# A change to a kernel

A Trainium2 kernel in Tile. Each change is traced through the code before it is run; then its result is given, and at the end why.

## The inputs

From the reference program:

~~~python
D_MODEL = 1024
BATCH = 1
SEQ = 2048
DEPTH = 1
DEC_BATCH = 1
DEC_SEQ = 2048
PAST_LEN = 128
HEAD_DIM = 64
N_HEADS = 8
N_KV_HEADS = 2
Q_PER_KV = N_HEADS // N_KV_HEADS
ATTN_WIDTH = N_HEADS * HEAD_DIM
KV_WIDTH = N_KV_HEADS * HEAD_DIM
N_FGROUPS = 8
FGROUP_DIM = 64
F_WIDTH = N_FGROUPS * FGROUP_DIM
MIX_WIDTH = ATTN_WIDTH + F_WIDTH
IN_WIDTH = ATTN_WIDTH + 2 * KV_WIDTH + ATTN_WIDTH + F_WIDTH + F_WIDTH
PLE_DIM = 256
GRID_W = 64
Q_BLOCK = 128
ROPE_THETA = 10000.0
EPS = 1e-6
kernel_name = "hybrid_gqa_fnet_encoder"
_drawn_inputs = setup_inputs
def setup_inputs(seed: int = 0) -> dict:
    key = jax.random.key(seed)
    ks = jax.random.split(key, 16)
    f32 = jnp.float32
    nrm = lambda k, shape, s: jax.random.normal(k, shape, f32) * s
    return {
        "x_prompt": nrm(ks[0], (BATCH, SEQ, D_MODEL), 1.0),
        "x_sample": nrm(ks[1], (DEC_BATCH, DEC_SEQ, D_MODEL), 1.0),
        "p_prompt": nrm(ks[2], (DEPTH, BATCH, SEQ, PLE_DIM), 1.0),
        "p_sample": nrm(ks[3], (DEPTH, DEC_BATCH, DEC_SEQ, PLE_DIM), 1.0),
        "g_norm": 1.0 + nrm(ks[4], (DEPTH, D_MODEL), 0.02),
        "w_in": nrm(ks[5], (DEPTH, D_MODEL, IN_WIDTH), D_MODEL ** -0.5),
        "g_q": 1.0 + nrm(ks[6], (DEPTH, HEAD_DIM), 0.02),
        "g_k": 1.0 + nrm(ks[7], (DEPTH, HEAD_DIM), 0.02),
        "w_fmix": nrm(ks[8], (DEPTH, N_FGROUPS, FGROUP_DIM, FGROUP_DIM), FGROUP_DIM ** -0.5),
        "w_out": nrm(ks[9], (DEPTH, MIX_WIDTH, D_MODEL), MIX_WIDTH ** -0.5),
        "g_ple": 1.0 + nrm(ks[10], (DEPTH, D_MODEL), 0.02),
        "w_ple_gate": nrm(ks[11], (DEPTH, D_MODEL, D_MODEL), D_MODEL ** -0.5),
        "w_ple": nrm(ks[12], (DEPTH, PLE_DIM, D_MODEL), PLE_DIM ** -0.5),
        "g_final": 1.0 + nrm(ks[13], (D_MODEL,), 0.02),
    }
def setup_inputs(seed=0):
    import zlib
    import numpy as np
    out = dict(_drawn_inputs(seed))
    spreads = {}
    factors = {'g_norm': 7.738,
     'g_q': 8.0,
     'g_k': 8.0,
     'g_ple': 64.0,
     'g_final': 7.503,
     'p_prompt': 2.987,
     'p_sample': 2.979,
     'w_ple_gate': 4.461,
     'w_ple': 2.982}
    for name, (base, spread) in spreads.items():
        noise = np.random.default_rng([zlib.crc32(name.encode()), seed]).standard_normal(out[name].shape)
        drawn = base * np.exp(spread * noise) if base else spread * noise
        out[name] = __import__('jax').numpy.asarray(drawn.astype(out[name].dtype))
    for name, factor in factors.items():
        out[name] = (out[name] * factor).astype(out[name].dtype)
    return out
~~~

## The kernel

This version passes the check below. Parts that the changes do not touch are left out, as marked.

~~~python
import math
from contextlib import ExitStack
import numpy as np
import concourse.bass as bass
import concourse.tile as tile
import concourse.bass_isa as bass_isa
from concourse import mybir
F32 = mybir.dt.float32
F16 = mybir.dt.float16
I32 = mybir.dt.int32
AF = mybir.ActivationFunctionType
ALU = mybir.AluOpType
AX = mybir.AxisListType
PSUM = bass.MemoryType.PSUM
SEQ = 2048
DM = 1024
NT = 16
HD = 64
EPS = 1e-6
U_SC = 2.0 ** 8
# ... lines 21 to 23 left out
K_ONE = 2.0 ** 12
CAP = 5.0
FILL = 755.0
AHEAD = 13
PVG = 4
NBF = 5
NW = 14
AH = 2
FP = 2
RATE = 1.15
# ... lines 34 to 36 left out
O4 = 6
# ... lines 38 to 42 left out
def token_order():
    p = np.arange(64)
    order = np.zeros((NT, 128), int)
# ... lines 46 to 55 left out
def shape_constants():
# ... lines 57 to 69 left out
    for v, t in enumerate((0, 8, 1)):
        r = (order[t] - t) // 16
        for g, ms in enumerate(groups):
            for i, m in enumerate(ms):
# ... lines 74 to 76 left out
    def spectrum(g, tok):
# ... lines 78 to 81 left out
        i, slot = (0, 1) if mm == 64 else (groups[g].index(mm), 0)
        for t in range(NT):
# ... lines 84 to 107 left out
    ident = np.eye(128)
    return dict(
# ... lines 110 to 114 left out
        c_ident=ident.astype(f),
    )
class Build:
    def __init__(self, ctx, tc, a, y):
        self.ctx, self.tc, self.nc = ctx, tc, tc.nc
        self.a, self.y = a, y
        nc = self.nc
        ep = ctx.enter_context
        self.const = ep(tc.tile_pool(name="const", bufs=1))
        self.st = ep(tc.tile_pool(name="st", bufs=2))
        self.psF = ep(tc.tile_pool(name="psF", bufs=3, space=PSUM))
# ... lines 126 to 131 stand in the diff
        self.qTd = [d(f"qTd{s}", (NT, 128, 8, 128), F16) for s in range(2)]
        self.kTd = [d(f"kTd{s}", (2, 128, NT // 2, 3, 128), F16) for s in range(2)]
        self.vd = [d(f"vd{s}", (2, 128, NT, 64), F32) for s in range(2)]
        self.gd = [d(f"gd{s}", (128, NT, 512), F32) for s in range(2)]
        self.gfd = [d(f"gfd{s}", (NT, 128, 512), F32) for s in range(2)]
        self.fod = [d(f"fod{s}", (NT, 128, 512), F32) for s in range(2)]
        self.agd = [d(f"agd{s}", (2, 512, SEQ), F32) for s in range(2)]
        self.bdd = d("bdd", (128, 2, 4, 128), F32)
        self.wd = {}
    def bank(self):
        self.nx += 1
        if self.psX is not None and self.nx % 8 < 5:
            return self.psX.tile([128, 512], F32, name="ps_x")
        return self.psF.tile([128, 512], F32, name="ps_f")
    def defer(self, fn, first=False):
        if self.dq is None:
            fn()
            return [-1]
        tk = [None]
        def go():
            fn()
            tk[0] = self.nflush
        (self.d1 if first else self.dq).append(go)
        return tk
    def defer_slow(self, fn):
        if self.dq is None:
# ... lines 158 to 160 left out
        def go():
            fn()
            tk[0] = self.nflush - 1
        self.slow.append(go)
        return tk
    def run_slow(self, n):
        for _ in range(min(n, len(self.slow))):
# ... lines 168 to 172 left out
    def flush(self):
        self.flush1()
        q, self.dq = self.dq, []
        for fn in q:
            fn()
        self.nflush += 1
    def after(self, ticket, more=0):
        while self.dq is not None and (ticket[0] is None or self.nflush <= ticket[0] + more):
            yield None
    def keep(self, name, shape, dt=F32):
        return self.const.tile(shape, dt, name=name, tag=name)
    def rsqrt(self, x, n, u="", e=None, st=None):
        st = st or self.st
        e = e or self.nc.vector
        tl = lambda m: st.tile([128, n], F32, name=f"rs{u}{n}_{m}", tag=f"rs{u}{n}_{m}", bufs=2)
        y, hx = tl("y"), tl("hx")
        e.tensor_scalar(out=y[:].bitcast(I32), in0=x.bitcast(I32), scalar1=-0.5, scalar2=float(0x5F3759DF),
                        op0=ALU.mult, op1=ALU.add)
        e.tensor_scalar(out=hx[:], in0=x, scalar1=-0.5, scalar2=None, op0=ALU.mult)
        for it in range(3):
            t, z = tl("t"), tl(f"z{it}")
            e.tensor_tensor(out=t[:], in0=y[:], in1=y[:], op=ALU.mult)
            e.tensor_tensor(out=t[:], in0=t[:], in1=hx[:], op=ALU.mult)
            c = 1.5 if it < 2 else 0.5
            w = z if it < 2 else tl("w")
            if e is self.nc.vector:
                e.scalar_tensor_tensor(out=w[:], in0=t[:], scalar=c, in1=y[:], op0=ALU.add, op1=ALU.mult)
            else:
                e.tensor_scalar(out=t[:], in0=t[:], scalar1=c, scalar2=None, op0=ALU.add)
                e.tensor_tensor(out=w[:], in0=t[:], in1=y[:], op=ALU.mult)
            if it == 2:
                e.tensor_tensor(out=z[:], in0=y[:], in1=w[:], op=ALU.add)
            y = z
        return y
    def pow2(self, name, m, exp):
        nc, st = self.nc, self.st
        mm = st.tile([128, 1], F32, name="p2_mm")
        nc.gpsimd.partition_all_reduce(mm[:], m, 128, bass_isa.ReduceOp.max)
        return self.pow2_all(name, mm, exp)
    def pow2_all(self, name, mm, exp):
        nc, st = self.nc, self.st
        p = st.tile([128, 1], F32, name="p2_p")
# ... lines 215 to 231 left out
    def weights(self, blocks, stage, ahead):
        nc, st = self.nc, self.st
        sl = {}
        def load(i):
            if i < 8 * len(blocks):
                _, src, cols, _, _ = blocks[i // 8]
# ... lines 238 to 242 left out
        for b, (name, src, cols, g, dest) in enumerate(blocks):
            mx = st.tile([128, 8], F32, name="w_mx")
# ... lines 245 to 248 left out
            if g is not None:
                m2 = st.tile([128, 8], F32, name="w_m2")
                nc.vector.tensor_tensor(out=m2[:], in0=mx[:], in1=g[:], op=ALU.mult)
                mx = m2
# ... lines 253 to 273 left out
    def weight_far(self, name, src, cols, g, pool):
        nc, st = self.nc, self.st
        sl, ahead, nk = {}, AH, src.shape[0] // 128
        def load(j):
            if j < 2 * nk:
                sl[j] = pool.tile([128, 512], F32, name="w_st", tag="w2k", bufs=self.nw2k)
# ... lines 280 to 283 left out
        mx = st.tile([128, 8], F32, name="w_mx")
# ... lines 285 to 317 left out
    def embed_rows(self, pool):
        nc, st = self.nc, self.st
# ... lines 320 to 354 left out
    def mm(self, ps, lhs, rhs, n=512, ks=8):
# ... lines 356 to 379 left out
        self.ident = self.keep("ident", [128, 128])
        nc.gpsimd.dma_start(self.ident[:], a["c_ident"])
    def setup2(self, tmp):
        nc, a, st = self.nc, self.a, self.st
# ... lines 384 to 401 left out
    def channel_map(self, pool):
# ... lines 403 to 409 left out
        for _ in range(4):
            yield
        for v in range(2):
            ps = self.bank()
# ... lines 414 to 419 left out
    def scales(self):
        st = self.st
# ... lines 422 to 453 left out
    def project(self, P, PU, W, early, wkv, wq, wga, bg, mid):
        nc, st = self.nc, self.st
        CH, NC = 2, NT // 2
# ... lines 457 to 460 left out
        X, SU, R, HL, U, Z, QN, T1, QS, VL, RT, PQ, PK, KD, KS = ({} for _ in range(15))
        stores, stores_next = [], []
        ok = lambda j: j is not None and 0 <= j < n
# ... lines 464 to 486 left out
        def newton(iq, iu, sq):
            ms = P.tile([128, 11 * CH], F32, name="n_ms", bufs=2)
            q, u = ms[:, :10 * CH].rearrange("p (t h) -> p t h", t=CH), ms[:, 10 * CH:]
            if sq is not None:
                ss = P.tile([128, CH, 10], F32, name="q_ss", bufs=2)
# ... lines 492 to 529 left out
        def mm_q(i, tt):
            PQ[i, tt] = self.bank()
            uc = U[i]
            self.drain(self.mm(PQ[i, tt][:], lambda b, k: uc[:, tt, b, k, :], lambda b, k: W["q"][:, b, k, :]))
        def mm_kv(i, tt):
            PK[i, tt] = self.bank()
            uc = U[i]
            self.drain(self.mm(PK[i, tt][:, :256], lambda b, k: uc[:, tt, b, k, :], lambda b, k: W["kv"][:, b, k, :],
                               256))
        def mm_tile(i, tt):
# ... lines 540 to 552 left out
            def late():
                nc.vector.tensor_reduce(out=self.vmax[s][:, t:t + 1], in_=pkv[:, 128:256], op=ALU.max, axis=AX.X,
                                        apply_absolute_value=True)
                stores_next.append(lambda: nc.sync.dma_start(
                    self.vd[s][:, :, t, :].rearrange("v p d -> p v d"), vs[:, tt]))
            VL[i, tt] = late
        def norm_q(i, rs):
# ... lines 560 to 565 left out
            for _, sl, nh, g in heads:
                nc.gpsimd.tensor_tensor(out=t1[:, :, sl, :], in0=qn[:, :, sl, :],
# ... lines 568 to 570 left out
        def rope_q(i):
# ... lines 572 to 574 left out
            for _, sl, nh, g in heads:
                for tt in range(CH):
                    gv = rt[:, g, tt, 64:128].rearrange("p (a b c) -> p a b c", a=2, b=2)
                    for b in range(2):
                        nc.vector.tensor_tensor(out=r5(t2[:, tt, sl, :])[:, :, :, b, :],
                                                in0=r5(qn[:, tt, sl, :])[:, :, :, 1 - b, :],
                                                in1=gv[:, :, b, :].unsqueeze(1).to_broadcast([128, nh, 2, 16]),
                                                op=ALU.mult)
            nc.gpsimd.tensor_tensor(out=t1[:], in0=t1[:], in1=t2[:], op=ALU.add)
# ... lines 584 to 589 left out
        def hi_q(i):
            t1 = T1[i]
            qs = P.tile([128, CH, 8, 2, 64], F16, name="qs", bufs=1)
            ks = P.tile([128, 2, 3, CH, 64], F16, name="ks", bufs=1)
            nc.scalar.activation(qs[:, :, :, 0, :], t1[:, :, 0:8, :], AF.Copy)
            for b, x in enumerate((t1[:, :, 8:10, :], KD[i][:])):
                nc.scalar.activation(ks[:, :, b].rearrange("p v t d -> p t v d"), x, AF.Copy)
            QS[i] = qs, ks
        def lo_q(i):
# ... lines 599 to 602 left out
            kv = lambda b: ks[:, :, b].rearrange("p v t d -> p t v d")
            KS[i] = P.tile([128, CH, 2, 64], F32, name="ksum", bufs=1)
            nc.vector.tensor_tensor(out=res[:], in0=res[:], in1=kv(1), op=ALU.subtract)
            nc.vector.tensor_copy(kv(2), res[:])
            nc.vector.tensor_tensor(out=res[:], in0=res[:], in1=kv(2), op=ALU.subtract)
            nc.vector.tensor_tensor(out=KS[i][:], in0=t1[:, :, 8:10, :], in1=res[:], op=ALU.subtract)
            nc.vector.tensor_tensor(out=qs[:, :, :, 1, :], in0=t1[:, :, 0:8, :], in1=qs[:, :, :, 0, :], op=ALU.subtract)
            for tt in range(CH):
                t = c * CH + tt
                qT = P.tile([128, 8, 128], F16, name="qT", bufs=2)
                nc.sync.dma_start_transpose(qT[:], qs[:, tt].rearrange("p h b d -> p (h b d)"))
                stores_next.append(lambda t=t, qT=qT: nc.sync.dma_start(self.qTd[s][t], qT[:]))
            kT = P.tile([128, 2, 3, 128], F16, name="kT", bufs=1)
            nc.sync.dma_start_transpose(kT[:].rearrange("p v y r -> p (v y) r"),
                                        ks[:].rearrange("p v y t d -> p (v y t d)"))
            stores_next.append(lambda: nc.sync.dma_start(self.kTd[s][:, :, c].rearrange("v p y r -> p v y r"), kT[:]))
        def sweep_part(us):
            while us > 0 and sweeps:
                try:
                    us -= next(sweeps[0])
                    if done:
# ... lines 624 to 629 stand in the diff
        def append(i):
            sweeps.append(self.sweep_chunk(*steps[i], U.pop(i), P, self.WF))
        def make_u(i, iq=None):
            sq = square_z(iq) if iq is not None else None
            rs = newton(iq, i, sq)
            hi_u(i)
            for tt in range(CH):
                lo_u(i, tt)
            if iq is not None:
                norm_q(iq, rs)
        def until(g, word):
            while next(g) != word:
                pass
        def iteration(i):
            nonlocal stores, stores_next
            if ok(i + 4):
                load_x(i + 4, 0)
            if ok(i - 1):
# ... lines 648 to 652 left out
            if ok(i + 3):
                sq_u(i + 3)
            sq = square_z(i - 1) if ok(i - 1) else None
            if ok(i - 1):
                VL.pop((i - 1, 1))()
            if ok(i - 3):
                lo_q(i - 3)
            if ok(i - 2):
                rope_q(i - 2)
            rs = None
            if ok(i - 1) or ok(i + 2):
                rs = newton(i - 1 if ok(i - 1) else None, i + 2 if ok(i + 2) else None, sq)
            if ok(i):
                mm_tile(i, 0)
            sweep_part(1000.0 if i < n else (10.0, 8.0, 7.0, 100.0)[i - n])
            if ok(i - 1):
                norm_q(i - 1, rs)
            if ok(i + 2):
# ... lines 671 to 673 left out
            if ok(i + 4):
                load_x(i + 4, 1)
            if ok(i - 2):
                hi_q(i - 2)
            if ok(i):
                VL.pop((i, 0))()
            if ok(i):
                mm_tile(i, 1)
                append(i)
            if i == n - 3:
# ... lines 684 to 689 stand in the diff
        for tt in range(CH):
            load_x(0, tt)
        until(wkv, "loaded")
        for _ in range(2):
            next(wq)
        sq_u(0)
        newton(None, 0, None)
        hi_u(0)
        for _ in range(3):
            next(wkv)
# ... lines 700 to 715 left out
        append(0)
# ... lines 717 to 737 left out
        next(bg)
        done.append(True)
        sweep_part(1000.0)
        append(1)
# ... lines 742 to 751 left out
    def sweep_chunk(self, s, c, uc, pool, W):
        yield from self.sweep_f(s, c, uc, pool, W)
        yield from self.sweep_ga(s, c, uc, pool, W)
    def sweep_f(self, s, c, uc, pool, W):
        nc = self.nc
        CH = 2
        w2k = lambda n, k=512: pool.tile([128, 512], F32, name=n, tag="w2k", bufs=self.nw2k)
        F = {}
        def first(tt):
            t = c * CH + tt
            pf = self.bank()
# ... lines 763 to 767 left out
        for tt in range(CH):
            ps = self.bank()
            yield from self.mm(ps[:], lambda b, k: uc[:, tt, b, k, :], lambda b, k: W["f"][:, b, k, :])
            F[tt] = w2k("ft")
            nc.scalar.activation(F[tt][:], ps[:], AF.Copy, scale=self.sc["inv_f"][:])
        for tt in range(CH):
            t = c * CH + tt
            ps = self.bank()
            yield from self.mm(ps[:], lambda b, k: uc[:, tt, b, k, :], lambda b, k: W["gf"][:, b, k, :])
            gt = w2k("gt")
            self.silu2(gt[:], ps[:], self.sc["h_gf"], w2k("th"),
                       lambda t=t, gt=gt: nc.gpsimd.dma_start(self.gfd[s][t], gt[:]))
            yield first(tt)
    def sweep_ga(self, s, c, uc, pool, W):
        nc = self.nc
        CH = 2
        w2k = lambda n, k=512: pool.tile([128, 512], F32, name=n, tag="w2k", bufs=self.nw2k)
        n = CH * 128
        for r in range(4):
            ps = self.bank()
            yield from self.mm(ps[:, :n], lambda b, k: W["ga"][:, b, k, r * 128:(r + 1) * 128],
                               lambda b, k: uc[:, :, b, k, :], n)
            gt = w2k("gat")
            def more(r=r, gt=gt):
                nc.vector.tensor_reduce(out=self.tmax[s][:, c * 4 + r:c * 4 + r + 1], in_=gt[:, :n], op=ALU.max,
                                        axis=AX.X, apply_absolute_value=True)
                nc.gpsimd.dma_start(self.agd[s][1, r * 128:(r + 1) * 128, c * n:(c + 1) * n], gt[:, :n])
            self.silu2(gt[:, :n], ps[:, :n], self.sc["h_ga"], w2k("th"), more)
    def silu2(self, out, z, half, th, then):
        nc = self.nc
        n = out.shape[-1]
        nc.scalar.activation(th[:, :n], z, AF.Tanh, scale=half[:])
        self.defer(lambda: nc.vector.scalar_tensor_tensor(out=out, in0=th[:, :n], scalar=1.0, in1=z,
                                                          op0=ALU.add, op1=ALU.mult), True)
        self.defer(then)
    def fourier2(self, s, pool, hook=lambda: None):
# ... lines 804 to 828 left out
        def step():
            for _ in range(-(-len(todo) // 4) if len(todo) > 4 else 1):
                if todo:
                    todo.pop(0)()
        def mix(t, fT, fx):
            fo = [w2k("fo") for _ in range(2)]
            for y in (1, 0):
                ps = self.bank()
                for r in range(4):
                    o = ps[:, r * 128:(r + 1) * 128]
                    x = fx if y else None
                    nc.tensor.matmul(o, fT[:, r, y, :], self.bd[:, y, r, :], start=True, stop=x is None)
                    if x is not None:
                        nc.tensor.matmul(o, x[:, r, :], self.bd[:, 0, r, :], start=False, stop=True)
                if y:
                    nc.scalar.activation(fo[1][:], ps[:], AF.Copy)
                    step()
                    yield 0.86
            def both():
                for y in range(2):
                    nc.vector.tensor_tensor(out=fo[y][:], in0=ps[:], in1=fo[1][:],
                                            op=ALU.subtract if y else ALU.add)
                    nc.gpsimd.tensor_tensor(out=fo[y][:], in0=fo[y][:], in1=GF.pop((t, y))[:], op=ALU.mult)
            def fin():
                for y in range(2):
                    nc.vector.tensor_reduce(out=self.fmax[s][:, 2 * t + y:2 * t + y + 1], in_=fo[y][:], op=ALU.max,
# ... lines 855 to 861 stand in the diff
        nc.sync.dma_start(cx[:], self.a["c_dft2x"])
        for t in range(FP):
            loads(t)
        while todo:
            todo.pop(0)()
        for _ in range(3):
            yield None
        prev = iter(())
        for t in range(8):
# ... lines 871 to 874 left out
            for i in range(2):
                ps = self.bank()
                for r in range(4):
                    nc.tensor.matmul(ps[:, r * 128:(r + 1) * 128], g[i][:, r * 128:(r + 1) * 128], c[:, i, :],
                                     start=True, stop=True)
                nc.scalar.activation(fT[:, :, :, 64 * i:64 * i + 64], ps[:].rearrange("p (r y d) -> p r y d", r=4, y=2),
# ... lines 881 to 884 left out
                u = next(prev, None)
                if u is not None:
                    yield u
            if t == 0:
                fx = pool.tile([128, 4, 128], F32, name="fx", bufs=1)
                ps = self.bank()
                for r in range(4):
                    nc.tensor.matmul(ps[:, r * 128:(r + 1) * 128], g[0][:, r * 128:(r + 1) * 128], cx[:],
                                     start=True, stop=True)
                nc.scalar.activation(fx[:], ps[:].rearrange("p (r d) -> p r d", r=4), AF.Copy,
                                     scale=self.sc["h_gf"][:])
# ... lines 896 to 902 stand in the diff
            a, b = [[(s, kv, t) for t in range(NT)] for kv in range(2)]
            head, tail = (a[:LAG], []) if s else ([], b[NT - LAG:])
            a, b = a[len(head):], b[:NT - len(tail)]
            mix = sorted([((i + 0.5) / len(a), 0, x) for i, x in enumerate(a)] +
                         [((i + 0.5) / len(b) + 1e-3, 1, x) for i, x in enumerate(b)])
            units += head + [x for _, _, x in mix] + tail
        return units
    def attention(self, kvp):
        nc, st = self.nc, self.st
        units = self.unit_order()
# ... lines 913 to 926 stand in the diff
            s, kv, t = units[u]
            q1, q2 = [(pool if u > 1 else kvp).tile([128, 4, 128], F16, name=f"q{b}" if u > 1 else f"q{b}_0",
                                                    bufs=3 if u > 1 else 2) for b in (1, 2)]
            src = self.qTd[s][t][:, 4 * kv:4 * kv + 4, :]
            for b, q in enumerate((q1, q2)):
                for y in range(2):
                    nc.sync.dma_start(q[64 * y:64 * y + 64], src[64 * b:64 * b + 64])
            Q[u] = q1, q2
        def scores(u, j):
            s, kv, t = units[u]
            P[u, j] = p = pool.tile([128, 2, 512], F32, name="p32", bufs=P32)
            k = kt[s, kv, j // 4]
            todo = [] if j else [(kone, MR.pop(u))]
            todo += [(k[:, j % 4, y], Q[u][b]) for y, b in ((1, 0), (1, 1), (2, 0))]
            if j == 0:
                S[u] = [self.psS.tile([128, 512], F32, name="ps_s") for e in range(2)]
            for i, (w, q) in enumerate(todo):
                for e in range(2):
                    sl = slice(64 * e, 64 * e + 64)
                    nc.tensor.matmul(S[u][e][:], w[sl], q[sl].rearrange("p h q -> p (h q)"), start=j == i == 0,
# ... lines 947 to 949 left out
            if j == 1:
                ACC[u] = pool.tile([128, 2, 512], F32, name="acc", bufs=2)
                nc.gpsimd.tensor_tensor(out=ACC[u][:], in0=P[u, 0][:], in1=p[:], op=ALU.add)
            elif j > 1:
                nc.gpsimd.tensor_tensor(out=ACC[u][:], in0=ACC[u][:], in1=p[:], op=ALU.add)
            if j == 7:
                nc.gpsimd.tensor_tensor(out=ACC[u][:, 0, :], in0=ACC[u][:, 0, :], in1=ACC[u][:, 1, :], op=ALU.add)
                del Q[u], S[u]
# ... lines 958 to 979 stand in the diff
            nc.scalar.activation(nms[u % 2][:].rearrange("p (e c) -> p e c", e=2)[:, :, 0:4],
                                 m[:].unsqueeze(1).to_broadcast([128, 2, 4]), AF.Copy, scale=-1.0 / K_ONE)
        def max_rows(u):
# ... lines 983 to 989 stand in the diff
            s, kv, t = units[u]
            if j0 == 0:
                O[u] = self.psO.tile([128, 512], F32, name="ps_o")
            o = O[u]
            for j in range(j0, j0 + PVG):
                p = P.pop((u, j))
                for e in range(2):
                    c = 2 * j + e
                    nc.tensor.matmul(o[64 * e:64 * e + 64, :], vt[s, kv, c // 8][:, c % 8, :], p[:, e, :],
                                     start=(j == 0), stop=(j == 7))
            if j0 + PVG == 8:
                if u == last[s, kv]:
                    for b in range(2):
                        del vt[s, kv, b]
                gather(u)
        def gather(u):
            o = O.pop(u)
            tb = pool.tile([128, 2, 128], F32, name="tb", bufs=1)
            at = pool.tile([128, 2, 128], F32, name="at", bufs=2)
# ... lines 1009 to 1013 left out
            def add():
                for e in range(2):
                    sl = slice(64 * e, 64 * e + 64)
                    nc.vector.scalar_tensor_tensor(out=at[sl], in0=ov[sl, e], scalar=self.sc["a_scale"][sl, :],
                                                   in1=tb[sl], op0=ALU.mult, op1=ALU.add)
            self.defer(lambda: self.defer(add))
        def sums(u):
            s, kv, t = units[u]
            acc, at = ACC.pop(u), AT.pop(u)
            av = acc[:, 0, :].rearrange("p (c e q) -> p e c q", e=2, q=128)
            ps = self.bank()
            for e in range(2):
                nc.tensor.matmul(ps[64 * e:64 * e + 64, 0:256], ones[:], av[:, e], start=True, stop=True)
            r, x = ps[:, 256:512], at[:].rearrange("p c q -> p (c q)")
            nc.vector.reciprocal(r, ps[:, 0:256])
            nc.vector.tensor_tensor(out=x, in0=x, in1=r, op=ALU.mult)
            def store():
                nc.sync.dma_start(self.agd[s][0, kv * 256:(kv + 1) * 256, t * 128:(t + 1) * 128].rearrange(
# ... lines 1032 to 1076 stand in the diff
        m = st.tile([128, 4], F32, name="mx4")
        nc.vector.tensor_reduce(out=m[:, 0:1], in_=self.tmax[s][:], op=ALU.max, axis=AX.X)
        nc.vector.tensor_reduce(out=m[:, 1:2], in_=self.vmax[s][:], op=ALU.max, axis=AX.X)
        nc.vector.tensor_reduce(out=m[:, 2:3], in_=self.fmax[s][:], op=ALU.max, axis=AX.X)
        mm = st.tile([128, 4], F32, name="mx4r")
        nc.gpsimd.partition_all_reduce(mm[:, 0:3], m[:, 0:3], 128, bass_isa.ReduceOp.max)
        return mm
    def mix_scale(self, s, mm):
        nc, st = self.nc, self.st
        b = st.tile([128, 1], F32, name="mxb")
# ... lines 1087 to 1092 left out
    def mix(self, s, out):
        sc = []
        yield from self.after(self.defer(lambda: sc.append(self.mix_max(s))), 1)
        yield from self.after(self.defer(lambda: out.append(self.mix_scale(s, sc[0]))))
    def outp(self, pool0, ow, open_pool):
        nc, st = self.nc, self.st
        N2 = 2 * NT
        yv = [self.y[s].rearrange("o (t r) d -> t (o r) d", t=NT) for s in range(2)]
        X, M, PT, HT, IN, TK, TM = ({} for _ in range(7))
        ok = lambda t: 0 <= t < N2
        def load(t):
            ag = pool0.tile([128, 3, 4, 128], F32, name="ag", bufs=1)
            IN[t] = ag
            d = self.agd[t // NT].rearrange("a (k p) c -> a p k c", p=128)[:, :, :, t % NT * 128:(t % NT + 1) * 128]
            return [
                lambda: nc.sync.dma_start(ag[:, 0], d[0]),
                lambda: nc.sync.dma_start(ag[:, 2], d[1]),
                lambda: nc.sync.dma_start(ag[:, 1].rearrange("p k q -> p (k q)"), self.fod[t // NT][t % NT]),
                *[lambda: None] * PAD,
                lambda: TM.update({t: self.defer(lambda: nc.gpsimd.tensor_tensor(
                    out=ag[:, 0], in0=ag[:, 0], in1=ag[:, 2], op=ALU.mult))}),
            ]
        def load_x(t):
            X[t] = pool.tile([128, DM], F32, name="h", bufs=4)
            nc.sync.dma_start(X[t][:], self.xrow(t // NT, t % NT))
        def split(t):
            ag = IN.pop(t)[:, 0:2].rearrange("p a k q -> p (a k) q")
            msc = mix[t // NT][0]
            mh = pool0.tile([128, 2, 8, 128], F16, name="mh", bufs=MB)
            fT = pool0.tile([128, 2, 4, 128], F16, name="mT", bufs=MB)
            M[t] = mh, fT
            nc.scalar.activation(mh[:, 0], ag, AF.Copy, scale=msc[:])
            turn = lambda b: nc.sync.dma_start_transpose(fT[:, b], mh[:, b, 4:8, :].rearrange("p k q -> p (k q)"))
            turn(0)
            def low():
                nc.vector.scalar_tensor_tensor(out=mh[:, 1], in0=ag, scalar=msc[:], in1=mh[:, 0],
                                               op0=ALU.mult, op1=ALU.subtract)
                turn(1)
            return self.defer_slow(low)
        def load_p(t):
            PT[t] = pool.tile([128, 4, 128], F16, name="pT", bufs=2)
            nc.sync.dma_start(PT[t][:], self.ptd[t])
        def out1(t, n):
            ps = self.bank()
            mh, fT = M[t]
            yield from self.mm(ps[:], lambda b, k: mh[:, b, k, :] if k < 4 else fT[:, b, k - 4, :], lambda b, k: ow[f"wo{n}"][b][:, k, :])
            x = X[t]
            TK[t] = self.defer(lambda: nc.vector.scalar_tensor_tensor(
                out=x[:, n * 512:(n + 1) * 512], in0=ps[:], scalar=mix[t // NT][1][n][:], in1=x[:, n * 512:(n + 1) * 512],
                op0=ALU.mult, op1=ALU.add), True)
        def out3(t, n):
            sl = slice(n * 512, (n + 1) * 512)
            ps = self.bank()
            yield from self.mm(ps[:], lambda b, k: HT[t][:, b, k, :], lambda b, k: ow[f"pg{n}"][b][:, k, :])
            th = pool.tile([128, 512], F32, name="th", bufs=1)
            nc.scalar.activation(th[:], ps[:], AF.Tanh, scale=self.sc[f"h_pg{n}"][:])
            pp = self.bank()
            for _ in self.mm(pp[:], lambda b, k: PT[t][:, 2 * b + k, :], lambda b, k: wp[n][:, b, k, :], ks=2):
                pass
            x, h = X[t], self.sc[f"p_wp{n}"][:, t:t + 1]
            def fin():
                nc.vector.scalar_tensor_tensor(out=pp[:], in0=th[:], scalar=1.0, in1=pp[:], op0=ALU.add, op1=ALU.mult)
                nc.vector.scalar_tensor_tensor(out=x[:, sl], in0=pp[:], scalar=h, in1=x[:, sl],
                                               op0=ALU.mult, op1=ALU.add)
            TK[t] = self.defer(fin)
            yield 1.28
        def square(t, u, ss):
            if u == 0:
                sq = pool.tile([128, 2, DM], F16, name="h_hl", bufs=1)[:, 0, :]
            else:
                sq = pool.tile([128, DM], F16, name="sq", bufs=1)[:]
# ... lines 1164 to 1180 stand in the diff
            HT[t] = hT = pool.tile([128, 2, 8, 128], F16, name="hT", bufs=2)
            x = X[t]
            nc.scalar.activation(hl[:, 0, :], x[:], AF.Copy, scale=q[:])
            nc.sync.dma_start_transpose(hT[:, 0, :, :], hl[:, 0, :])
            def fin():
                nc.vector.scalar_tensor_tensor(out=hl[:, 1, :], in0=x[:], scalar=q[:], in1=hl[:, 0, :],
                                               op0=ALU.mult, op1=ALU.subtract)
                nc.sync.dma_start_transpose(hT[:, 1, :, :], hl[:, 1, :])
            return self.defer_slow(fin)
        def ready(t):
            while not self.passed.issuperset((t // NT, kv, t % NT) for kv in range(2)):
                yield None
        def prep(t):
            yield from ready(t)
# ... lines 1195 to 1197 left out
            if t == NT // 2:
                yield from self.mix(1, mix)
            yield from self.after(TM.pop(t), 1)
            while MB == 1 and t - 1 in M:
                yield None
            tm.append(split(t))
        def along(g, pr):
            for us in g:
                next(pr, None)
                yield us
        mix = []
        yield from self.mix(0, mix)
        yield from ready(0)
        first = load(0)
        for f in first[:-1]:
            f()
        yield None
        first[-1]()
        yield from self.after(TM.pop(0))
        yield from self.after(split(0), 2)
        yield "go"
        pool = open_pool()
        (wp, gfin), later = self.out_consts(pool)
        load_x(0)
        t4, tm = [-1], []
        for t in range(N2 + 2):
            ss = st.tile([128, 2], F32, name="h_ss")
            if not (ok(t) and ok(t - 2)):
                nc.gpsimd.memset(ss[:], 1.0)
            pr = prep(t + 1) if ok(t + 1) else iter(())
            if ok(t):
                yield from along(out1(t, 0), pr)
            if ok(t - 2):
                yield from self.after(tf)
                square(t - 2, 1, ss)
            if ok(t):
                yield from along(out1(t, 1), pr)
                M.pop(t)
            if ok(t - 1):
                yield from self.after(tk)
            if ok(t):
                load_p(t)
            if ok(t - 1):
                yield from along(out3(t - 1, 0), pr)
            if ok(t):
# ... lines 1243 to 1253 stand in the diff
                tf = TK[t - 1]
            if t == 0:
                for _ in range(4):
                    yield None
            if ok(t):
                tk = out2(t, q)
            if ok(t + 1):
                yield from self.after(t3)
                load_x(t + 1)
                yield from pr
                yield from self.after(tm.pop())
    def drain(self, g):
        for _ in g:
            pass
    def interleave(self, att, fill, total, steps):
        budget, done, n, live = 0.0, 0.0, float(steps), True
        self.dq = []
        for share in att:
            if n > 0:
                budget += max(total - done - budget, 0.0) / n * share
                n -= share
            budget = min(budget, CAP)
            while budget > 0 and live:
                try:
                    us = next(fill)
                except StopIteration:
                    live = False
                    break
                if us is None:
                    break
                budget -= us
                done += us
        self.flush()
        self.flush()
        self.run_slow(99)
        self.dq = None
    def run(self):
        nc, tc, a = self.nc, self.tc, self.a
        w_in = a["w_in"][0]
        cols = dict(q=(0, 512), kv=(512, 768), ga=(768, 1280), f=(1280, 1792), gf=(1792, 2304))
        pool = lambda n, b=1, **k: tc.tile_pool(name=n, bufs=b, reuse_waits="tile", **k)
        w_stack = ExitStack()
        with pool("psA", 5, space=PSUM) as self.psX, pool("A", side="right") as A:
            with pool("A1", side="right") as A1:
                u_stack = ExitStack()
                AU = u_stack.enter_context(pool("AU", side="right"))
                def early():
                    u_stack.close()
                    KV = w_stack.enter_context(pool("kv"))
                    self.atts = self.attention(KV)
                    next(self.atts)
                W, self.WF = {}, {}
                block = lambda n, d: (n, w_in[:, cols[n][0]:cols[n][1]], cols[n][1] - cols[n][0], self.gn, d)
                for n in ("q", "kv"):
                    W[n] = A.tile([128, 2, 8, cols[n][1] - cols[n][0]], F16, name="wr_" + n)
# ... lines 1309 to 1326 left out
                def wtile(n):
                    def go():
                        self.WF[n] = WP.tile([128, 2, 8, 512], F16, name="w_" + n, tag="w16")
                        return self.WF[n]
                    return go
                wkv = self.weights([block("kv", lambda: W["kv"])], places([("qn", 1), ("t2", 1)], 4), 8)
# ... lines 1333 to 1337 left out
                def rest():
                    names = iter((self.scale_f, self.scale_gf, self.scale_ga))
                    for g in (self.weights([block(n, wtile(n)) for n in ("f", "gf")], stage, 8), wga):
                        for x in g:
                            if x == "split":
                                next(names)()
                            yield x
                    yield True
                    for n in range(2):
                        c = slice(n * 512, (n + 1) * 512)
                        yield from self.weight_far(f"wo{n}", a["w_out"][0][:, c], 512, None, A1)
                        yield from self.weight_far(f"pg{n}", a["w_ple_gate"][0][:, c], 512, self.gp, A1)
                        yield from self.weight_far(f"wp{n}", a["w_ple"][0][:, c], 512, None, A1)
                    yield from self.embed_rows(A1)
                    yield from self.channel_map(A1)
# ... lines 1353 to 1355 left out
        self.psX = None
        att_stack = ExitStack()
        WP1 = w_stack.enter_context(pool("wts1"))
        AP = att_stack.enter_context(pool("att"))
        self.psS = att_stack.enter_context(pool("psS", 2, space=PSUM))
        self.psM = att_stack.enter_context(pool("psM", 1, space=PSUM))
        self.psO = att_stack.enter_context(pool("psO", 1, space=PSUM))
        fill_stack = ExitStack()
        def att():
            yield self.atts.send(AP)
            yield from self.atts
        def fill():
            self.nw2k = NW
            C0 = fill_stack.enter_context(pool("C0", side="right"))
            with pool("B", side="right") as B:
                self.bd = B.tile([128, 2, 4, 128], F32, name="bd")
                nc.sync.dma_start(self.bd[:], self.bdd)
                ow = {}
                def wload(n, k, pool):
                    if k == 0:
                        w = pool.tile([128, 2, 8, 512], F16, name="w_" + n, tag="w16")
                        ow[n] = [w[:, b] for b in range(2)]
                    for b in range(2):
                        nc.sync.dma_start(ow[n][b][:, 2 * k:2 * k + 2, :], self.wd[n][:, b, 2 * k:2 * k + 2, :])
# ... lines 1380 to 1387 stand in the diff
                out, go = self.outp(C0, ow, lambda: fill_stack.enter_context(pool("C", side="right"))), None
                for us in self.fourier2(1, B, hook):
                    go = go or next(out)
                    yield us
                hook(16)
            while not go:
                yield None
                go = next(out)
# ... lines 1396 to 1402 stand in the diff
            self.drain(f)
        fill_stack.close()
        w_stack.close()
    def out_consts(self, pool):
        nc, a = self.nc, self.a
        wp = [pool.tile([128, 2, 2, 512], F16, name=f"wp{n}") for n in range(2)]
        gfin = pool.tile([128, DM], F32, name="gfin")
        return (wp, gfin), [lambda n=n: nc.sync.dma_start(wp[n][:], self.wd[f"wp{n}"]) for n in range(2)] + [
            lambda: nc.sync.dma_start(gfin[:], a["g_final"].rearrange("(o d) -> o d", o=1).to_broadcast([128, DM]))]
# ... lines 1412 to 1428 left out
def kernel(**inputs):
    import concourse.bacc as bacc
    from concourse.bass_utils import run_bass_kernel_spmd
# ... lines 1432 to 1437 left out
    outs = [nc.dram_tensor(f"out_{i}", (1, SEQ, DM), F32, kind="ExternalOutput").ap() for i in range(2)]
# ... lines 1439 to 1442 left out
~~~

## The check

Each version is built for the chip and then run in the instruction-level simulator with its race detector on. The run must end, and the outputs must be finite and agree with the reference within bounds. A version can fail by a data race, a semaphore race, a deadlock, NaN or inf, wrong values, a read of memory that it has not written, or a refusal by the build. The simulator fills memory that was never written with NaN and refuses most reads of bytes that still belong to an earlier tile. Tile gives a tile its slot at its first write; tiles of one tag take their slots in the order in which the code first writes them, while other ready work may be reordered; a deadlock over slots is found when the kernel is built. The race detector takes semaphore waits and drains, with what follows from them, as order. Queue order serves between TensorE's matmuls and transposes, except in the row-tile case below; on another engine it does not order a compute instruction's write after an earlier compute instruction's read, whatever the distance. It also counts as data races, when nothing orders them, two engines on one PSUM bank and 32-partition quadrant, reads included; two matmuls from different row tiles of one tiling mode into one bank and quadrant; and two Pool instructions in which different Q7 cores both read or both write the same 16 partitions, the cores being counted from each operand's start partition. A wait on an engine's compute instruction covers its earlier compute instructions. Most reads of SBUF or PSUM bytes last written under another tensor's name are refused, padding included.

## Change 1, to the kernel above

~~~diff
--- before.py
+++ after.py
@@ -126,6 +126,7 @@
         self.psX, self.nx = None, 0
         self.dq, self.d1, self.nflush, self.bg = None, [], 0, iter(())
         self.slow, self.passed, self.step = [], set(), 0
+        self.ahead = iter(())
         self.nw2k = 10
         self.sc = {}
         d = lambda n, s, t: nc.dram_tensor(n, s, t, kind="Internal").ap()
@@ -624,6 +625,8 @@
                         done.append(True)
                         if len(done) % NBF == 0:
                             next(bg, None)
+                        if len(done) % NBF == 2:
+                            next(self.ahead, None)
                 except StopIteration:
                     del sweeps[0]
         sweeps, done = [], []
@@ -684,6 +687,7 @@
                 early()
             if i == n + 3:
                 self.drain(bg)
+                self.drain(self.ahead)
                 for f in stores_next:
                     f()
                 del stores_next[:]
@@ -855,7 +859,7 @@
                                             axis=AX.X, apply_absolute_value=True)
                     tiles(nc.sync.dma_start, t, y, self.fod, fo[y], False)
             self.defer(both, True)
-            self.tick = self.defer(lambda: self.defer(fin))
+            self.tick = self.defer(lambda: self.defer(lambda: self.defer(lambda: self.defer(fin))))
             step()
             yield 0.86
         cx = pool.tile([128, 128], F32, name="c2x", bufs=1)
@@ -896,7 +900,7 @@
                 yield 0.86
             prev = mix(t, fT, fx)
         yield from prev
-        yield from self.after(self.tick, 1)
+        yield from self.after(self.tick, 3)
     def unit_order(self):
         units = []
         for s in range(2):
@@ -913,14 +917,14 @@
         n = len(units)
         last = {units[u][:2]: u for u in range(n)}
         kt, vt, Q, P, O, MX, ACC, AT, M4, S, MR = {}, {}, {}, {}, {}, {}, {}, {}, {}, {}, {}
-        def load_kv(s, kv, pool):
+        def load_kv(s, kv):
             for b in range(2):
-                k = pool.tile([128, 4, 3, 128], F16, name="k", bufs=2)
+                k = kvp.tile([128, 4, 3, 128], F16, name=f"k{kv}", bufs=2)
                 for h in range(2):
                     nc.sync.dma_start(k[:, 2 * h:2 * h + 2], self.kTd[s][kv][:, 4 * b + 2 * h:4 * b + 2 * h + 2])
                 kt[s, kv, b] = k
             for b in range(2):
-                v = pool.tile([128, 8, 64], F32, name="v", bufs=2)
+                v = kvp.tile([128, 8, 64], F32, name=f"v{kv}", bufs=2)
                 nc.sync.dma_start(v[:], self.vd[s][kv][:, 8 * b:8 * b + 8])
                 vt[s, kv, b] = v
         def load_q(u):
@@ -958,22 +962,30 @@
                 if u == last[s, kv]:
                     for b in range(2):
                         del kt[s, kv, b]
-        def maxima(u, k):
+        def maxima(u, k, first=False):
             s, kv, t = units[u]
             h, half = k // 2, k % 2
-            ps = self.psM.tile([128, 1024], F32, name="ps_m")
+            if first:
+                ps = [self.bank()[:] for _ in range(2)]
+            else:
+                pm = self.psM.tile([128, 1024], F32, name="ps_m")
+                ps = [pm[:, c * 512:(c + 1) * 512] for c in range(2)]
             for c in range(2):
                 sl = slice(64 * c, 64 * c + 64)
-                nc.tensor.matmul(ps[:, c * 512:(c + 1) * 512], Q[u][0][sl, h, :], kt[s, kv, half][sl, :, 0, :],
-                                 start=True, stop=True)
+                nc.tensor.matmul(ps[c], Q[u][0][sl, h, :], kt[s, kv, half][sl, :, 0, :], start=True, stop=True)
             if k == 0:
-                MX[u] = st.tile([128, 4, 2], F32, name="a_mx", bufs=2)
-            nc.vector.reduce_max(MX[u][:, h, half:half + 1], ps[:], axis=AX.X)
+                MX[u] = st.tile([128, 4, 2, 2 if first else 1], F32, name="a_mx", tag=f"a_mx{int(first)}", bufs=2)
+                if first:
+                    nc.gpsimd.memset(MX[u][:], -3e38)
+            if first:
+                yield
+            for c, x in enumerate(ps if first else [pm[:]]):
+                nc.vector.reduce_max(MX[u][:, h, half, c:c + 1], x, axis=AX.X)
             if k < 7:
                 return
             mx = MX.pop(u)
             m = st.tile([128, 4], F32, name="a_m4", bufs=2)
-            nc.vector.tensor_reduce(out=m[:], in_=mx[:], op=ALU.max, axis=AX.X)
+            nc.vector.tensor_reduce(out=m[:], in_=mx[:].rearrange("p h a b -> p h (a b)"), op=ALU.max, axis=AX.X)
             M4[u] = m
         def negate(u):
             m = M4.pop(u)
@@ -983,7 +995,7 @@
             nm = nms[u % 2]
             ps = self.bank()
             nc.tensor.matmul(ps[:, 0:128], nm[:], self.ident[:], start=True, stop=True)
-            MR[u] = mr = pool.tile([128, 4, 128], F16, name="mr", bufs=1)
+            MR[u] = mr = kvp.tile([128, 4, 128], F16, name="mr", bufs=1)
             nc.vector.tensor_tensor(out=mr[:], in0=ps[:, 0:128].unsqueeze(1).to_broadcast([128, 4, 128]),
                                     in1=own[:].unsqueeze(2).to_broadcast([128, 4, 128]), op=ALU.mult)
         def pv(u, j0):
@@ -1032,45 +1044,54 @@
                     "(c p) q -> p c q", p=128), at[:])
                 self.passed.add((s, kv, t))
             self.defer(store)
-        load_kv(0, 0, kvp)
-        for u in range(2):
-            load_q(u)
-        pool = yield 0.0
-        nms = [pool.tile([128, 128], F32, name=f"nm{i}", bufs=1) for i in range(2)]
+        for kv in range(2):
+            load_kv(0, kv)
+            load_q(kv)
+        nms = [kvp.tile([128, 128], F32, name=f"nm{i}", bufs=1) for i in range(2)]
         for x in nms:
             nc.gpsimd.memset(x[:], 0.0)
+        kone = kvp.tile([128, 128], F16, name="kone", bufs=1)
+        nc.gpsimd.memset(kone[:], K_ONE)
+        own = kvp.tile([128, 4], F32, name="own", bufs=1)
+        nc.gpsimd.tensor_tensor(out=own[:], in0=self.ident[:, 0:4], in1=self.ident[:, 64:68], op=ALU.add)
+        def lead(g):
+            v, k = divmod(g + AHEAD, 8)
+            if v < n:
+                yield from maxima(v, k, g < 0)
+            if k == 1 and 0 <= v - 1 < n:
+                negate(v - 1)
+        def turn(g):
+            v, k = divmod(g + 2, 8)
+            if k == 0 and 0 <= v < n:
+                max_rows(v)
+        def leads():
+            for g in range(-AHEAD, 0):
+                yield from lead(g)
+                yield
+                turn(g)
+        self.ahead = leads()
+        pool = yield 0.0
         ones = pool.tile([128, 64], F32, name="ones", bufs=1)
         nc.gpsimd.memset(ones[:], 1.0)
-        kone = pool.tile([128, 128], F16, name="kone", bufs=1)
-        nc.gpsimd.memset(kone[:], K_ONE)
-        own = pool.tile([128, 4], F32, name="own", bufs=1)
-        nc.gpsimd.tensor_tensor(out=own[:], in0=self.ident[:, 0:4], in1=self.ident[:, 64:68], op=ALU.add)
-        load_kv(0, 1, pool)
-        fresh = {last[0, kv]: (kv, p) for kv, p in enumerate((kvp, pool))}
-        for g in range(-AHEAD, 8 * n + 7):
+        fresh = {last[0, kv]: kv for kv in range(2)}
+        for g in range(8 * n + 7):
             self.step = g
             self.flush()
             u, j = g // 8, g % 8
             if j == 0 and 0 <= u and u + 2 < n:
                 load_q(u + 2)
             if j == 4 and u - 1 in fresh:
-                load_kv(1, *fresh[u - 1])
+                load_kv(1, fresh[u - 1])
             if 0 <= u < n:
                 scores(u, j)
-            v, k = divmod(g + AHEAD, 8)
-            if v < n:
-                maxima(v, k)
-            if k == 1 and 0 <= v - 1 < n:
-                negate(v - 1)
+            self.drain(lead(g))
             if j == 4 and 0 <= u - 1 < n:
                 sums(u - 1)
             heavy = (g - 1) % PVG == PVG - 1 and 0 <= g - 1 < 8 * n
             if heavy:
                 self.run_slow(2 if j == 0 else 1)
                 pv((g - 1) // 8, (g - 1) % 8 - PVG + 1)
-            v, k = divmod(g + 2, 8)
-            if k == 0 and 0 <= v < n:
-                max_rows(v)
+            turn(g)
             yield 0 if heavy else RATE if g >= 8 * n // 2 else 1 if g > FIRST else SLOW
     def mix_max(self, s):
         nc, st = self.nc, self.st
@@ -1164,17 +1185,21 @@
             nc.scalar.activation(sq, X[t][:], AF.Square, accum_out=ss[:, u:u + 1])
         def norm(ss):
             ms = st.tile([128, 2], F32, name="h_ms")
-            nc.gpsimd.tensor_scalar(out=ms[:], in0=ss[:], scalar1=1.0 / DM, scalar2=EPS, op0=ALU.mult, op1=ALU.add)
-            r = self.rsqrt(ms[:], 2, "h", nc.gpsimd)
+            e = nc.vector if self.dq is None else nc.gpsimd
+            e.tensor_scalar(out=ms[:], in0=ss[:], scalar1=1.0 / DM, scalar2=EPS, op0=ALU.mult, op1=ALU.add)
+            r = self.rsqrt(ms[:], 2, "h", e)
             q = st.tile([128, 1], F32, name="h_r")
-            nc.gpsimd.tensor_scalar(out=q[:], in0=r[:, 0:1], scalar1=U_SC, scalar2=None, op0=ALU.mult)
+            e.tensor_scalar(out=q[:], in0=r[:, 0:1], scalar1=U_SC, scalar2=None, op0=ALU.mult)
             return q, r
         def out4(t, r):
             x = X.pop(t)
             def fin():
-                nc.vector.scalar_tensor_tensor(out=x[:], in0=x[:], scalar=r[:, 1:2], in1=gfin[:],
-                                               op0=ALU.mult, op1=ALU.mult)
-                nc.gpsimd.dma_start(yv[t // NT][t % NT], x[:])
+                last = t == N2 - 1
+                for i in range(1 + last):
+                    sl = slice(512 * i, 512 * i + 512 if last else DM)
+                    nc.vector.scalar_tensor_tensor(out=x[:, sl], in0=x[:, sl], scalar=r[:, 1:2], in1=gfin[:, sl],
+                                                   op0=ALU.mult, op1=ALU.mult)
+                    (nc.sync if last else nc.gpsimd).dma_start(yv[t // NT][t % NT][:, sl], x[:, sl])
             return self.defer_slow(fin)
         def out2(t, q):
             hl = pool.tile([128, 2, DM], F16, name="h_hl", bufs=1)
@@ -1243,11 +1268,15 @@
                 yield from self.after(TK[t])
                 square(t, 0, ss)
             q, r = norm(ss)
-            t3 = t4
+            t3, tn, o4 = t4, [self.nflush], ok(t - 2)
             for i, us in enumerate(along(out3(t - 1, 1), pr) if ok(t - 1) else [0.0] * 8):
-                if i == O4 and ok(t - 2):
-                    t4 = out4(t - 2, r)
+                if o4 and i >= O4 and (self.dq is None or self.nflush > tn[0] + 3):
+                    t4, o4 = out4(t - 2, r), False
                 yield us
+            if self.dq is not None and ok(t - 1):
+                yield from self.after(tn, 3)
+            if o4:
+                t4 = out4(t - 2, r)
             if ok(t - 1):
                 PT.pop(t - 1)
                 HT.pop(t - 1)
@@ -1380,8 +1409,10 @@
                 wl = [lambda n=n, k=k, p=p: wload(n, k, p)
                       for n, p in (("wo0", WP), ("wo1", WP), ("pg0", WP1), ("pg1", WP)) for k in range(4)]
                 self.WF.clear()
+                calls = []
                 def hook(n=1):
-                    for _ in range(n):
+                    calls.append(n)
+                    for _ in range(n if n > 1 else len(calls) % 2):
                         if wl:
                             wl.pop(0)()
                 yield from self.fourier2(0, B, hook)
@@ -1396,7 +1427,7 @@
             yield from out
         with tc.manual_schedule(engines={_E.PE, _E.Activation, _E.DVE, _E.SP}):
             f = fill()
-            self.interleave(att(), f, FILL, 8 * 64 * (PVG - 1) // PVG * (1 + RATE) / 2 + AHEAD + 7 * RATE)
+            self.interleave(att(), f, FILL, 8 * 64 * (PVG - 1) // PVG * (1 + RATE) / 2 + 7 * RATE)
         self.step = 10 ** 9
         att_stack.close()
         with pool("psD", 5, space=PSUM) as self.psX:
~~~

### Trace

**Step 1. Hunks in order.**
- `__init__`: adds `self.ahead`, an empty iterator.
- `sweep_part`: advances `self.ahead` when `len(done) % 5 == 2`. At `i == n + 3` it is drained.
- `fourier2`: `fin` is deferred two flushes more, and the final wait becomes 3.
- `load_kv`: always `kvp`, tags `k0/k1/v0/v1`, two buffers each.
- `maxima`: becomes a generator. The `first` form uses two `bank()` tiles and a `[128,4,2,2]` maximum tile under its own tag.
- `max_rows`: `mr` moves to `kvp`.
- Attention setup: `nm*`, `kone`, `own`, kv 1 and 13 lead steps move before `yield 0.0`. The loop starts at 0.
- `norm`: VectorE when `dq is None`.
- `out4`: the last tile is split in two and stored from SP.
- `outp`: `out4` waits for four flushes.
- `hook`: acts on every other call.
- - `interleave`: `steps` loses `AHEAD`.

**Step 2. Do the lead steps cover the same work?** Old g = -13..-1 gives g+13 = 0..12: unit 0 with k 0..7, then unit 1 with k 0..4. In `leads()`, g = -4 gives v=1, k=1, so `negate(0)`. g = -2 makes `turn` call `max_rows(0)`. Both precede `scores(0,0)`, which pops `MR[0]`. In the loop, g=0 gives v=1, k=5; g=3 gives v=2, k=0, whose `Q[2]` is loaded at g=0; g=4 gives k=1, so `negate(1)`; g=6 calls `max_rows(1)`. `mr` has one buffer, and its second write follows the g=0 reads in the code. Nothing is lost if few sweep steps remain, because `self.drain(self.ahead)` finishes the generator.

**Step 3. Is the mixed maximum tile of unit 1 fully written?** k=0 is `first`, so the tile has four values per h and is memset to -3e38. k 0..4 write c=0 and 1. k 5..7 run with `first` false: `[pm[:]]` writes c=0 only, over both chunks. c=1 keeps -3e38, which is finite and loses every max. For unit 2 on, the last dimension is 1 and `h (a b)` gives two values. Each `reduce_max` output is `[128,1]`. No NaN arises here.

**Step 4. Names before definition.** `leads` runs after `nms`, `kone` and `own` exist. `pool` is unbound before `send(AP)`, but `load_q(0)` and `load_q(1)` pick `kvp`, and `mr` and `load_kv` no longer name `pool`. `own` reads `self.ident`, loaded during setup into the constant pool.

**Step 5. Does kv head 1 load before its data is stored?** The `kTd` store writes `[:, :, c]` for both v, and the `vd` store covers `"v p d"`. Head 0 was already loaded whole at this point, and the same DMAs write head 1, so those writes stand earlier in the code and Tile tracks the DRAM dependency.

**Step 6. PSUM in the lead.** The two matmuls use rows 0-63 and 64-127, which are different row tiles. Their outputs are two separate `bank()` tiles, and live tiles never share a bank. Each writes 512 fp32, one bank. The VectorE reduce reads one PSUM input. `bank()` cycles 5 `psX` and 3 `psF` slots, reuse coming 8 calls later. A held pair that crosses an iteration boundary sees two banks from `mm_tile(i,1)`, two from `mm_tile(i+1,0)`, one or two of the sweep, perhaps one of `bg`: up to about 7 counted with itself or slightly more. Could a ninth write wait on a reduce placed later? The reduce needs only its matmul, already issued, and it is on another engine. If this phase is list-scheduled it proceeds; whether it is manually ordered stands in left-out lines.

**Step 7. Slots of `k{kv}`.** s=1 loads run at j=4 with u-1 = `last[0,kv]`. `del kt` came at j=7 of that unit, `del vt` when `pv(.., 4)` ran at g = 8u. All readers are in the code by then. Lookahead into s=1 reaches v=u+2 around then, exactly as before, since g+13 is unchanged. Each head keeps two slots for its two halves.

**Step 8. Space.** `kvp` gains k 6144, v 4096, nm 1024, kone 256, mr 1024 and own: about 12.5 KB per partition during the end of `project`. `early()` first closes `AU`. The attention pool loses the same tiles, so that phase is about level. The size of `AU` is not printed, so the total cannot be formed.

**Step 9. `fin` four levels deep.** The outer function runs at flush N and sets the ticket to N; `fin` runs in flush N+3, after which `nflush` is N+4. `after(self.tick, 3)` waits while `nflush <= N+3`. That matches, so `mix_max` reads `fmax` only after every `fin`. The `fo` tiles live two flushes longer, under tag `w2k` with 14 slots if the `w2k` helper here is like the sweep's. SP runs in code order here, so a load that needs an `fo` slot whose store is not yet placed would lock. A tile pair costs about four 0.86 units, near two shares at 755/421 = 1.8 per share, so about one more pair (2 slots) is live. `loads` and its tags are left out, so the count stays open. This is a real exposure, not a shown fault.

**Step 10. Halved `hook`.** 16 loads; whatever is left is issued by `hook(16)`, where `n > 1` takes all. `out1` comes only after "go" and the fourier loop stops advancing `out` once `go` is set, so `ow` is complete.

**Step 11. `outp` timing.** `tn=[nflush]`; from `i >= O4` on, `out4` runs in the loop once `nflush > tn+3` or `dq` is None, else after `after(tn, 3)`. `o4` guarantees exactly one call. `after(t3)` still precedes `load_x(t+1)`: X for t+1, t, t-1 and t-2 makes 4, matching `bufs=4`. `r` of iteration t-1 is read by a function run by the end of iteration t, so two buffers hold. If attention ends mid-wait, `run_slow(99)` and `dq = None` release it.

**Step 12. `norm` and the split store.** VectorE takes the `scalar_tensor_tensor` branch of `rsqrt`, with SBUF operands, already used by the first phase. `out4` for t=31 covers columns 0-511 and 512-1023; other tiles use `slice(0, 1024)`. SP stores have no cast.

**Step 13. Weighing.** No certain fault is shown. The riskiest new access is the partly filled maximum tile of unit 1, closed by `nc.gpsimd.memset(MX[u][:], -3e38)`. What stays open is a slot lock over `fo` or lack of space in `kvp`, neither supported by printed lines. The forecast is a pass, with deadlock the next likeliest.

Verdict before the run: it passes the check (chance of passing: 71 in 100).

### Result

The version deadlocked.

~~~text
DeadlockException: Deadlock detected!
Tile ps_f_7412 (needed by I-7414, InstMatmult from kernel.py::975) is waiting for a slot of tag 'ps_f' (without tag= or offset=, a tile's tag is its name) of pool 'psF' (bufs=3); all of that tag's slots are held by ps_f_7296, ps_f_7390, ps_f_7411.
If the tiles on a line above must be live at the same time, raise bufs= for their tag or give some of them another tag.
  line 1470, in kernel: with tile.TileContext(nc) as tc:
~~~

## Trying a fix

I-7414 is the second matmul of a first-form `maxima` pair: `ps_f_7411` and `ps_f_7412` are its two `bank()` tiles. All three `psF` slots are held. `ps_f_7411` is read only by a `reduce_max` placed after `yield`. `ps_f_7390`, 21 numbers earlier, is likely a sweep product still accumulating, since `self.ahead` advances between its yields. `ps_f_7296` is likely a k/v bank that `VL.pop((i, 0))()` reads after the sweep. Two holders and a pair need four. The line `ps = [self.bank()[:] for _ in range(2)]` set it off; step 6 counted calls, not live tiles. A repair can keep the pair out of `psF` and stop holding it over other work. `psX` has five slots; taking from it directly leaves the `nx` rotation alone.

~~~diff
--- before.py
+++ after.py
@@ -967,5 +967,5 @@
             h, half = k // 2, k % 2
             if first:
-                ps = [self.bank()[:] for _ in range(2)]
+                ps = [self.psX.tile([128, 512], F32, name="ps_x")[:] for _ in range(2)]
             else:
                 pm = self.psM.tile([128, 1024], F32, name="ps_m")
@@ -978,8 +978,8 @@
                 if first:
                     nc.gpsimd.memset(MX[u][:], -3e38)
+            for c, x in enumerate(ps if first else [pm[:]]):
+                nc.vector.reduce_max(MX[u][:, h, half, c:c + 1], x, axis=AX.X)
             if first:
                 yield
-            for c, x in enumerate(ps if first else [pm[:]]):
-                nc.vector.reduce_max(MX[u][:, h, half, c:c + 1], x, axis=AX.X)
             if k < 7:
                 return
~~~

The pair now takes two of five `psX` slots, and its reduces stand directly behind its matmuls, so no later TensorE work separates a write from its release. While both are live there is room for three other `psX` tiles. `max_rows(0)` still takes one `bank()` tile, read at once. The tile name stays `ps_x`, so no PSUM is added. The open risks are left-out holders of `psX` slots, and the `fo` slots that the first deadlock may have hidden. Chance of passing: 73 in 100.

The patched version passed the check.

The run fits the message, in which the pair's claim on `psF` meets the stop, but it changed the pool and the place of the `yield` together; the patched version was not run on a chip. Who held the other two slots stays a guess at left-out lines. The patch cures the fault, but the stop does not support "stop holding it over other work" as a requirement. Moving the `yield` gives up the gap before the reduces. `max_rows` still calls `bank()`, for one tile.

## Why change 1 failed

A tile waits for a slot of its own tag, as the message says. `bank()` sends `nx % 8` of 5, 6 and 7 to `psF`, so a pair that falls whole into `psF`, as this one does, fits there only while at most one other `psF` tile is live. Before the change the maxima used `psM`, and no lead step ran between the matmuls of a sweep. The deadlock also needs the later readers to stay behind this matmul in the order being built; the lines that set that order are not printed.

On a chip. The build stops while the instructions are being ordered, so no program exists and nothing reaches a chip.

The trace in hindsight. Step 6 went wrong. Its "`bank()` cycles 5 `psX` and 3 `psF` slots, reuse coming 8 calls later" treats two tags as one ring of eight. A fourth live `psF` tile blocks, however many `psX` slots are free.

It then assumed "The reduce needs only its matmul, already issued". At the stop the pair's second matmul was not yet placed, and both reduces stand behind it in the code. The other holders were not asked about, although the printed `yield from self.mm(ps[:], ...)` and `VL.pop((i, 0))()` after `sweep_part` point to them. "If this phase is list-scheduled it proceeds" left the deciding condition open.

Step 13 named deadlock as next likeliest, but over `fo` slots. The message names `psF`, and the patched version passes with the `fo` lines as they were.

To carry over. When a change takes PSUM tiles from a helper that alternates between pools, above all several at once or in the middle of another generator's matmul run, count live tiles for each tag separately at the worst rotation position. Include half-accumulated banks and banks whose readers come later in the code.
